# A change to a kernel

A Trainium2 kernel in Tile. Each change is traced through the code before it is run; then its result is given, and at the end why.

## The inputs

From the reference program:

~~~python
D_MODEL = 2048
BATCH = 1
SEQ = 512
DEPTH = 2
MEM_TOKENS = 256
EPS = 1e-6
ROPE_THETA = 10000.0
Q_BLOCK = 128
MLA_HEADS = D_MODEL // 256
QK_NOPE_DIM = 128
QK_ROPE_DIM = 64
QK_HEAD_DIM = QK_NOPE_DIM + QK_ROPE_DIM
V_HEAD_DIM = 128
Q_LORA_RANK = D_MODEL // 4
KV_LORA_RANK = D_MODEL // 8
MLA_WIDTH = MLA_HEADS * V_HEAD_DIM
CONV_WIDTH = D_MODEL // 4
CONV_K = 3
MEM_HEADS = 4
MEM_HEAD_DIM = D_MODEL // 16
MEM_WIDTH = MEM_HEADS * MEM_HEAD_DIM
MIX_WIDTH = MLA_WIDTH + CONV_WIDTH + MEM_WIDTH
IN_SPLITS = (Q_LORA_RANK, KV_LORA_RANK, QK_ROPE_DIM, CONV_WIDTH, CONV_WIDTH, CONV_WIDTH, MEM_WIDTH, MIX_WIDTH)
IN_COLS = Q_LORA_RANK + KV_LORA_RANK + QK_ROPE_DIM + 3 * CONV_WIDTH + MEM_WIDTH + MIX_WIDTH
kernel_name = "hybrid_mla_shortconv_memory_encoder"
_drawn_inputs = setup_inputs
def setup_inputs(seed: int = 0) -> dict:
    key = jax.random.key(seed)
    ks = jax.random.split(key, 16)
    f32 = jnp.float32
    def w(k, shape, fan_in):
        return jax.random.normal(k, shape, f32) * (fan_in ** -0.5)
    def gain(k, shape):
        return 1.0 + 0.02 * jax.random.normal(k, shape, f32)
    x = jax.random.normal(ks[0], (BATCH, SEQ, D_MODEL), f32)
    mem = jax.random.normal(ks[1], (BATCH, MEM_TOKENS, D_MODEL), f32)
    offset = jax.random.randint(ks[2], (BATCH, 1), 0, 4096, dtype=jnp.int32)
    positions = (offset + jnp.arange(SEQ, dtype=jnp.int32)[None, :]).astype(jnp.int32)
    return {
        "x": x,
        "mem": mem,
        "positions": positions,
        "pre_norm_g": gain(ks[3], (DEPTH, D_MODEL)),
        "w_in": w(ks[4], (DEPTH, D_MODEL, IN_COLS), D_MODEL),
        "q_norm_g": gain(ks[5], (DEPTH, Q_LORA_RANK)),
        "w_uq": w(ks[6], (DEPTH, Q_LORA_RANK, MLA_HEADS * QK_HEAD_DIM), Q_LORA_RANK),
        "kv_norm_g": gain(ks[7], (DEPTH, KV_LORA_RANK)),
        "w_ukv": w(ks[8], (DEPTH, KV_LORA_RANK, MLA_HEADS * (QK_NOPE_DIM + V_HEAD_DIM)), KV_LORA_RANK),
        "conv_w": w(ks[9], (DEPTH, CONV_K, CONV_WIDTH), CONV_K),
        "mem_norm_g": gain(ks[10], (DEPTH, D_MODEL)),
        "w_mk": w(ks[11], (DEPTH, D_MODEL, MEM_WIDTH), D_MODEL),
        "w_mv": w(ks[12], (DEPTH, D_MODEL, MEM_WIDTH), D_MODEL),
        "w_o": w(ks[13], (DEPTH, MIX_WIDTH, D_MODEL), MIX_WIDTH),
        "post_norm_g": gain(ks[14], (DEPTH, D_MODEL)),
    }
def setup_inputs(seed=0):
    import zlib
    import numpy as np
    out = dict(_drawn_inputs(seed))
    spreads = {}
    factors = {'q_norm_g': 8.0, 'kv_norm_g': 8.0, 'mem_norm_g': 8.0}
    for name, (base, spread) in spreads.items():
        noise = np.random.default_rng([zlib.crc32(name.encode()), seed]).standard_normal(out[name].shape)
        drawn = base * np.exp(spread * noise) if base else spread * noise
        out[name] = __import__('jax').numpy.asarray(drawn.astype(out[name].dtype))
    for name, factor in factors.items():
        out[name] = (out[name] * factor).astype(out[name].dtype)
    return out
~~~

## The kernel

This version passes the check below. Parts that the changes do not touch are left out, as marked.

~~~python
import concourse.bass as bass
import concourse.tile as tile
from concourse import mybir
from concourse.masks import make_identity
F32 = mybir.dt.float32
F32R = mybir.dt.float32r
I32 = mybir.dt.int32
AF = mybir.ActivationFunctionType
ALU = mybir.AluOpType
AX = mybir.AxisListType
P = 128
D = 2048
# ... lines 13 to 17 left out
NOPE = 128
# ... lines 19 to 26 left out
SC_MEM = 128 ** -0.5
# ... lines 28 to 34 left out
def inv_two_pi_parts(n, bits=12):
# ... lines 36 to 39 left out
    for _ in range(n):
# ... lines 41 to 52 left out
class Unit:
    def __init__(self, key, loads=(), more=None, plus=None, alloc=None, gain=None, keep=None, other=None):
        self.key = key
        self.loads = loads
        self.more = more
# ... lines 58 to 63 left out
class Program:
    def __init__(self, nc, raw, hi, lo, ahead=2, loads_ahead=6, more_ahead=5):
        self.nc = nc
        self.pools = raw, hi, lo
# ... lines 68 to 79 left out
    def add(self, fn, units=(), room=0.0, ahead=None):
        self.steps.append((list(units), fn, room, self.ahead if ahead is None else ahead))
    def defer(self, cost, fn):
        self.queue.append((cost, fn))
    def until(self, there):
        if not there():
            while not there():
                self.queue.pop(0)[1]()
            self.flush()
    def settle(self):
        while self.queue:
            self.queue.pop(0)[1]()
        self.flush()
    def run(self):
        nc = self.nc
        raw, hip, lop = self.pools
        seq = [u for us, *_ in self.steps for u in us]
# ... lines 97 to 101 left out
        after = {a: b for cs in users.values() for a, b in zip(cs, cs[1:])}
        first_more = [c for c, u in enumerate(seq) if u.more is not None and users[u.key][0] == c]
# ... lines 104 to 116 left out
                if u.loads:
                    t = raw.tile([P, 1024], F32, tag="raw", name=f"wr{len(tiles)}")
                    off = 0
                    for src in u.loads:
                        off = move(nc.sync, t, off, src)
                    tiles[u.key] = t[:, :off]
                if u.plus is not None:
                    t = raw.tile([P, 1024], F32, tag="raw", name=f"wr{len(tiles)}")
                    off = move(nc.sync, t, 0, u.plus)
                    tiles[at["load"]] = t[:, :off]
                    if u.keep is not None:
                        tiles[u.keep] = t[:, :off]
                at["load"] += 1
                if u.behind is not None:
                    u.behind()
        def more(c):
            u = seq[c]
            move(nc.gpsimd, tiles[u.key], 0, u.more, accum_op=ALU.add)
        self.load = load
        late = []
        def flush():
            while late:
# ... lines 139 to 145 stand in the diff
        def meet(key):
            if any(e[2:] == (key,) for e in late):
                flush()
        self.flush, self.later, self.meet = flush, later, meet
        def prep(upto):
            while at["prep"] < min(upto, len(seq)):
                c = at["prep"]
                load(c + 1)
                while first_more and first_more[0] <= c + self.more_ahead:
                    load(first_more[0] + 1)
                    more(first_more.pop(0))
                u = seq[c]
                src = tiles[u.key]
                if any(e[0] == u.key for e in late):
                    flush()
                if u.plus is not None:
                    nc.vector.tensor_tensor(src, src, tiles[c], op=ALU.add)
                if u.other is not None:
                    nc.vector.tensor_tensor(src, src, tiles[u.other], op=ALU.add)
                at["prep"] += 1
                n = src.shape[-1]
                if u.alloc is None:
                    hi = hip.tile([P, 1024], F32R, tag="wh", name=f"wh{c}")
                    lo = lop.tile([P, 1024], F32R, tag="wl", name=f"wl{c}")
                else:
                    hi, lo = u.alloc()
                outs[c] = (hi[:, :n], lo[:, :n])
                if u.gain is None:
                    nc.scalar.copy(hi[:, :n], src)
                    flush()
                    def rest(c=c, n=n, src=src, hi=hi, lo=lo):
                        nc.vector.tensor_tensor(lo[:, :n], src, hi[:, :n].bitcast(F32), op=ALU.subtract)
                        if c in after and seq[after[c]].more is not None:
                            more(after[c])
                    late.append((u.key, rest))
                    if not self.lag:
                        flush()
                else:
                    flush()
                    for k, g in enumerate(u.gain()):
                        h = slice(k * (n // 2), (k + 1) * (n // 2))
                        nc.scalar.activation(hi[:, h], src[:, h], AF.Copy, scale=g)
                        nc.vector.scalar_tensor_tensor(lo[:, h], src[:, h], g, hi[:, h].bitcast(F32),
                                                       op0=ALU.mult, op1=ALU.subtract)
# ... lines 190 to 192 left out
        for units, fn, room, ahead in self.steps:
            n = len(units)
            if n:
# ... lines 196 to 199 left out
                flush()
# ... lines 201 to 208 left out
        flush()
def encoder(tc, x, mem, positions, pre_norm_g, w_in, q_norm_g, w_uq, kv_norm_g, w_ukv, conv_w,
# ... lines 211 to 220 left out
    hi_p = pool("hi", bufs=3, reuse_waits="tile")
    lo_p = pool("lo", bufs=3, reuse_waits="tile")
    piece = pool("piece", bufs=PIECES, reuse_waits="tile")
    slabs = pool("slabs", bufs=SLABS, reuse_waits="tile")
    banks = pool("banks", bufs=8, space=bass.MemoryType.PSUM)
    dram = pool("dram", space=bass.MemoryType.DRAM)
    pr = Program(nc, raw_p, hi_p, lo_p)
    add = pr.add
    G = {}
    n_id = [0]
    def nm(s):
        n_id[0] += 1
        return f"{s}_{n_id[0]}"
    def bank(name="ps", dt=F32):
        return banks.tile([P, 512], dt, tag="bank", name=nm(name))
    def slab(name, dt=F32):
        return slabs.tile([P, D], dt, tag="slab", name=nm(name))
    def scrap(name, w=512, dt=F32):
        return piece.tile([P, 512], dt, tag="piece", name=nm(name))[:, :w]
    def small(w=1, tag="st"):
        return stat.tile([P, w], F32, tag=tag, name=nm(tag))
    def mm3(ps, a, b, first, last, **kw):
        (ah, al), (bh, bl) = a, b
        nc.tensor.matmul(ps, ah, bh, start=first, stop=False, **kw)
        nc.tensor.matmul(ps, ah, bl, start=False, stop=False, **kw)
        nc.tensor.matmul(ps, al, bh, start=False, stop=last, **kw)
# ... lines 247 to 255 stand in the diff
        r = small(w, "r")
        nc.gpsimd.tensor_tensor(r, ms, G["mhalf"][:, :w], op=ALU.pow)
        return r
    def row(t, src):
        nc.sync.dma_start(t, src.partition_broadcast(P))
    def setup():
        ident = scrap("ident", P)
        make_identity(nc, ident)
        identr = const.tile([P, P], F32R, name="identr")
        nc.vector.tensor_copy(identr, ident)
        mhalf = const.tile([P, 4], F32, name="mhalf")
        nc.gpsimd.memset(mhalf, -0.5)
        G.update(ident=identr.bitcast(F32), identr=identr, mhalf=mhalf, junk=const.tile([P, 512], mybir.dt.bfloat16, name="junk"))
        rows = scrap("rows", P)[:KT * 2 * depth + 18 * depth]
        n = KT * depth
        nc.scalar.dma_start(rows[:n], pre_norm_g.rearrange("l (k p) -> (l k) p", p=P))
        nc.scalar.dma_start(rows[n:2 * n], mem_norm_g.rearrange("l (k p) -> (l k) p", p=P))
        m = 2 * n + 12 * depth
        nc.scalar.dma_start(rows[2 * n:m], conv_w.rearrange("l k (c p) -> (l k c) p", p=P))
        nc.sync.dma_start(rows[m:m + 4 * depth], q_norm_g.rearrange("l (k p) -> (l k) p", p=P))
        nc.sync.dma_start(rows[m + 4 * depth:], kv_norm_g.rearrange("l (k p) -> (l k) p", p=P))
        G["rows"] = rows
# ... lines 278 to 282 left out
        ps = bank("cps")
# ... lines 284 to 298 left out
    def tables():
        n = NT * HALF
        v = {}
        def begin():
# ... lines 303 to 310 left out
            nc.vector.tensor_tensor(a2, ang, v["a1"].bitcast(F32), op=ALU.subtract)
            v["ti"] = scrap("rti", n, I32)
            nc.vector.memset(tot, 0.0)
        def term(hi, part):
            def g():
                a2, f, tot = (v["scr"][:, i, :] for i in (1, 3, 4))
                a = v["a1"].bitcast(F32) if hi else a2
                nc.vector.tensor_scalar_mul(v["ti"], a, part)
                nc.vector.scalar_tensor_tensor(f, a, part, v["ti"], op0=ALU.mult, op1=ALU.subtract)
                nc.vector.tensor_tensor(tot, tot, f, op=ALU.add)
            return g
        def wave(shift):
            def g():
# ... lines 324 to 331 left out
                nc.vector.tensor_scalar(f, f, MAGIC, None, op0=ALU.subtract)
                nc.vector.tensor_tensor(f, src, f, op=ALU.subtract)
# ... lines 334 to 345 left out
        for k in range(4, -1, -1):
            for hi in (False, True):
                pr.defer(0.8, term(hi, parts[k]))
# ... lines 349 to 351 left out
    class Left:
# ... lines 353 to 355 left out
        def split(self, name, p, src):
            t = self.ops[name, p] = slab(f"{name}{p}", F32R)
            c = src.shape[-1]
            hi, lo = (t[:, o:o + 1024].rearrange("p (k c) -> p k c", c=c) for o in (0, 1024))
            nc.scalar.copy(hi, src)
            pr.later(lambda: nc.vector.tensor_tensor(lo, src, hi.bitcast(F32), op=ALU.subtract), (name, p))
# ... lines 362 to 369 left out
    def combine(left, p, a11, a12, a21, a22):
        def put_off(fn, *args, **kw):
            def f():
                pr.flush()
# ... lines 374 to 377 left out
        put_off(nc.vector.tensor_tensor, a22, a22, a21, op=ALU.subtract)
        split("S1", a22)
        put_off(nc.vector.scalar_tensor_tensor, a22, a22, -1.0, a11, op0=ALU.mult, op1=ALU.subtract)
# ... lines 381 to 383 left out
        put_off(nc.vector.tensor_tensor, a21, a11, a21, op=ALU.subtract)
# ... lines 385 to 390 left out
    def group(left, key, w, block, slot, passes, final, hold=None, by_two=False):
        bk = {}
        apart = passes is HEAD or passes is FIRST
        def unit(q, c):
            def of(name, *loads, more=None, plus=None, alloc=None, **kw):
                return Unit((key, name, c), [block(h, j, c) for h, j in loads],
                            None if more is None else block(*more, c), None if plus is None else block(*plus, c), alloc,
# ... lines 398 to 404 left out
            if q == "P5":
                if passes is FIRST:
                    return of("T", (0, 0), more=(0, 1))
                return of("T", *([(0, 0)] if apart else []), plus=(0, 1))
            return {"P6": lambda: of("T", more=(1, 1)), "P4": lambda: of("T", more=(1, 0), alloc=hold),
# ... lines 410 to 412 left out
        def ended(q, tt):
            ps = bk[q][tt][:, :w]
            s = {(i, j): slot(i, j, tt) for i in range(2) for j in range(2)}
            if q == "P1":
                if apart:
                    nc.scalar.copy(s[1, 0], ps)
                elif passes is STEADY:
                    nc.scalar.copy(s[0, 0], ps)
# ... lines 421 to 423 left out
            elif q == "P2":
                if passes is SECOND or passes is FOUR:
                    nc.scalar.copy(s[0, 0], ps)
# ... lines 427 to 429 left out
            elif q == "P5":
                if apart:
                    plus(s[1, 1], s[1, 0], ps)
                else:
                    nc.scalar.copy(s[1, 1], ps)
            elif q == "P6":
                plus(s[1, 1], s[1, 1], ps)
                if passes is FOUR:
                    nc.vector.tensor_tensor(s[0, 1], bk["P3"][tt][:, :w], s[1, 1], op=ALU.subtract)
                    final(0, 1, tt)
            elif q == "P3" and passes is not FOUR:
                nc.vector.tensor_tensor(s[0, 1], ps, s[1, 1], op=ALU.subtract)
                final(0, 1, tt)
            elif q == "P7":
                nc.vector.scalar_tensor_tensor(s[1, 1], ps, -1.0, s[1, 1], op0=ALU.mult, op1=ALU.subtract)
# ... lines 445 to 447 left out
                else:
                    nc.scalar.copy(s[1, 0], ps)
# ... lines 450 to 459 left out
        def products(q, c, tt, ops):
            hi, lo = (a.rearrange("p (j c) -> p j c", j=2) for a in ops)
# ... lines 462 to 464 left out
            for j in range(2):
                mm3(bk[q][tt][:, :w], left.stationary(LEFT[q], 2 * c + j, tt), (hi[:, j, :], lo[:, j, :]),
                    c == 0 and j == 0 and not chained, c == 3 and j == 1, **({"skip_group_check": True} if chained else {}))
        def step(q, c):
            def f(*ops):
                if c == 0:
                    banks_for(q)
                for tt in range(2):
                    products(q, c, tt, ops[0])
                    if c == 3:
                        pr.flush()
# ... lines 476 to 485 left out
        def piece_of(q, tt, c):
            def f(*ops):
# ... lines 488 to 492 left out
                if c == 3:
                    pr.flush()
# ... lines 495 to 526 left out
    def transpose_rows(l, t, src, quarters=range(4), on=None):
# ... lines 528 to 531 left out
        for q in quarters:
# ... lines 533 to 535 left out
            if (on or (nc.vector if t < 2 else nc.scalar)) is nc.vector:
                nc.vector.tensor_tensor(hT[:, 4 * q:4 * q + 4, :], ps.rearrange("p (j c) -> p j c", j=4),
                                        g[:, 4 * q:4 * q + 4, :].broadcast_to([P, 4, P]), op=ALU.mult)
# ... lines 539 to 564 left out
    def projection(l):
# ... lines 566 to 570 left out
        C = {}
        def own(*names):
            def f():
                for n in names:
                    C[n] = slab(n).rearrange("p (t c) -> p t c", t=NT)
            return f
        def slot_of(a, b):
            return lambda i, j, tt: C[(a, b)[j]][:, 2 * i + tt, :]
        def fin_u(i, j, tt):
            t = 2 * i + tt
            key = "u", t
            C[key] = C.get(key, 0) + 1
            if C[key] == 2:
                nc.vector.tensor_tensor(C["gc"][:, t, :], C["gc"][:, t, :], C["xi"][:, t, :], op=ALU.mult)
        def fin_g(i, j, tt):
            t = 2 * i + tt
            key = "g", t
            C[key] = C.get(key, 0) + 1
            if j == 1:
                nc.scalar.activation(C["gg"][:, t, :], C["gg"][:, t, :], AF.Silu)
            if C[key] == 2:
                nc.vector.tensor_tensor(C["gb"][:, t, :], C["gb"][:, t, :], C["gg"][:, t, :], op=ALU.mult)
        def own_lat():
            two = [slab("lat") for _ in range(2)]
            C["lat"] = [two[t // 2][:, (t % 2) * 1024:(t % 2) * 1024 + 832] for t in range(NT)]
        lat = lambda i, j, tt: C["lat"][2 * i + tt][:, j * 416:(j + 1) * 416]
        skip = lambda i, j, tt: None
        L = G["left"]
        gs = [
            group(L, (l, 0), 512, block((O_GC, O_XI), 512), slot_of("gc", "xi"), HEAD if l else FIRST, fin_u,
                  by_two=l == 0),
            group(L, (l, 1), 512, block((O_GB, O_G + 1024), 512), slot_of("gb", "gg"), HEAD, fin_g),
            group(L, (l, 2), 512, block((O_G + 1536, O_QM), 512), slot_of("gm", "qm"), STEADY, skip),
            group(L, (l, 3), 416, block((0, 416), 416), lat, STEADY, skip),
            group(L, (l, 4), 512, block((O_G, O_G + 512), 512), slot_of("ga0", "ga1"), STEADY, skip),
        ]
        owns = [own("gc", "xi"), own("gb", "gg"), own("gm", "qm"), own_lat, own("ga0", "ga1")]
        return C, gs, owns
# ... lines 609 to 612 left out
    def mem_factor(t):
        def f():
            ssq = small(NT, "ssq4")
            for k in range(4):
                nc.scalar.activation(G["junk"], G[f"mraw{t}"][:, k * 512:(k + 1) * 512], AF.Square,
                                     accum_out=ssq[:, k:k + 1])
            tot = small(1, "tot2")
            nc.vector.tensor_reduce(tot, ssq, axis=AX.X, op=ALU.add)
            G[f"mr{t}"] = rsqrt_mean(tot, D)
        return f
    def mem_rows(t):
        def f():
            xt = G[f"mhs{t}"] = G.pop(f"mraw{t}")
            if t == 0:
                nc.scalar.activation(xt, xt, AF.Copy, scale=G[f"mr{t}"])
            else:
                for h in range(2):
                    cs = slice(h * 1024, (h + 1) * 1024)
                    nc.vector.tensor_scalar_mul(xt[:, cs], xt[:, cs], G[f"mr{t}"])
        return f
    def mem_turn(q):
        if q % 4 == 0:
            G.setdefault("mT", []).append((slab("mH", F32R), slab("mL", F32R)))
        ps = bank("mps")
        for j in range(2):
            for t in range(2):
                kt = 2 * q + j
# ... lines 640 to 648 stand in the diff
        t = slab(("mH", "mL")[i % 2], F32R)
        nc.gpsimd.dma_start(t, G["mTd"][i])
        if i % 2 == 0:
            G["mT half"] = t
        else:
            G.setdefault("mT", []).append((G.pop("mT half"), t))
    def mem_kt(kt, sl=slice(None)):
        return tuple(t.rearrange("p (k c) -> p k c", c=256)[:, kt % 8, sl] for t in G["mT"][kt // 8])
    def mem_steps(l):
        def unit(name, w, kp):
            return Unit((name, l, kp), [w[kp * 256:(kp + 1) * 256, :].rearrange("(a p) c -> p a c", p=P)],
                        gain=lambda: [G[f"gm_{l}"][:, 2 * kp + a:2 * kp + a + 1] for a in range(2)])
        def keys(kp):
            def f(wk):
                if kp == 0:
                    two = [bank("mk") for _ in range(2)]
                    G["mk"] = [two[i // 2][:, (i % 2) * MT:(i % 2 + 1) * MT] for i in range(4)]
                    G["mv"] = [bank("mv") for _ in range(2)]
                kh, kl = (a.rearrange("p (j c) -> p j c", j=2) for a in wk)
                for i in range(4):
                    for j in range(2):
                        mm3(G["mk"][i], (kh[:, j, i * P:(i + 1) * P], kl[:, j, i * P:(i + 1) * P]),
                            mem_kt(2 * kp + j), kp == 0 and j == 0 and i % 2 == 0, kp == 7 and j == 1,
                            skip_group_check=True)
                if kp == 7:
                    km = G["Km"] = slab("Km", F32R).rearrange("p (s i c) -> p s i c", s=2, i=4)
                    for i in range(4):
                        split_to(km[:, 0, i, :], km[:, 1, i, :], G["mk"][i])
            return f
        def values(kp):
            def f(wv):
                vh, vl = (a.rearrange("p (j c) -> p j c", j=2) for a in wv)
                for t in range(2):
                    for j in range(2):
                        mm3(G["mv"][t], mem_kt(2 * kp + j, slice(t * P, (t + 1) * P)), (vh[:, j, :], vl[:, j, :]),
                            kp == 0 and j == 0, kp == 7 and j == 1)
                if kp < 7:
                    return
                vm = G["Vm"] = slab("Vm", F32R).rearrange("p (s t c) -> p s t c", s=2, t=2)
                for t in range(2):
                    split_to(vm[:, 0, t, :], vm[:, 1, t, :], G["mv"][t])
                G.pop("mT")
                if l > 0:
                    for n in ("Km", "Vm"):
                        d = G[n + "d"] = dram.tile([P, D], F32, name=f"{n}d{l}")
                        nc.gpsimd.dma_start(d, G.pop(n).rearrange("p a b c -> p (a b c)").bitcast(F32))
            return f
        return [s for kp in range(8) for s in ((keys(kp), [unit("mk", w_mk[l], kp)], 0.8),
                                               (values(kp), [unit("mv", w_mv[l], kp)], 0.8))]
# ... lines 698 to 703 left out
        ps = bank("tps")
# ... lines 705 to 709 left out
            G["ys"][k] = slab("y").rearrange("p (j c) -> p j c", j=4)
        return G["ys"][k]
    def gate_turn(j, view, c):
        def f():
            ps = turn4(view, c)
            nc.scalar.activation(y_slab(j // 4)[:, j % 4, :], ps, AF.Silu)
        return f
    def conv_turn(l, c, C):
        def f():
            u = turn4(lambda t: C["gc"][:, t, :], c)
            y, w = y_slab(2)[:, c, :], G[f"cw{l}"]
            nc.vector.tensor_scalar_mul(y, u, w[:, 1, c:c + 1])
            nc.vector.scalar_tensor_tensor(y[:, 1:], u[:, :S - 1], w[:, 0, c:c + 1], y[:, 1:], op0=ALU.mult, op1=ALU.add)
            nc.vector.scalar_tensor_tensor(y[:, :S - 1], u[:, 1:], w[:, 2, c:c + 1], y[:, :S - 1],
                                           op0=ALU.mult, op1=ALU.add)
            g = turn4(lambda t: C["gb"][:, t, :], c)
            nc.vector.tensor_tensor(y, y, g, op=ALU.mult)
        return f
    def qm_turn(j, C):
        def f():
            if j == 0:
                G["Qm"] = tuple(slab(n, F32R).rearrange("p (i c) -> p i c", i=4) for n in ("QmH", "QmL"))
# ... lines 732 to 739 stand in the diff
        ssq = small(NT, "ssq4")
        for t, v in enumerate(views):
            nc.scalar.activation(junk, v, AF.Square, accum_out=ssq[:, t:t + 1])
        r = rsqrt_mean(ssq, n, NT)
        if by:
            nc.gpsimd.tensor_scalar(r, r, by, None, op0=ALU.mult)
        for t, v in enumerate(views):
            nc.vector.tensor_scalar_mul(v, v, r[:, t:t + 1])
    def latents_begin(l, C):
        G["q"] = [v[:, :QR_] for v in C["lat"]]
        G["kv"] = [v[:, O_KV:O_KV + KVR] for v in C["lat"]]
        normalise(G["q"], QR_, SC_MLA)
        normalise(G["kv"], KVR)
    def k_rope(C):
        v = {}
        def turned(t):
            if t == 0:
                v["m"] = scrap("kpm").rearrange("p (b t s i) -> p b t s i", b=2, t=NT, s=2)
            m1, m2 = v["m"][:, 0], v["m"][:, 1]
            kp = C["lat"][t][:, O_PE:O_PE + ROPE].rearrange("p (s i) -> p s i", s=2)
            nc.vector.tensor_tensor(m1[:, t], kp, G["cos2"][:, t], op=ALU.mult)
            for s in range(2):
                nc.vector.tensor_tensor(m2[:, t, s, :], kp[:, 1 - s, :], G["sin2"][:, t, s, :], op=ALU.mult)
        def ends():
            m1, m2 = v["m"][:, 0], v["m"][:, 1]
            nc.vector.tensor_tensor(m1, m1, m2, op=ALU.add)
            k_rope_split(m1)
        for t in range(NT):
            pr.defer(0.8, lambda t=t: turned(t))
        pr.defer(1.2, ends)
    def k_rope_split(m1):
# ... lines 771 to 773 left out
        for d in range(2):
            nc.scalar.copy(krA[:, :, d, :], kr)
        for d in range(2):
            nc.vector.tensor_tensor(krB[:, :, d, :], kr, krA[:, :, d, :].bitcast(F32), op=ALU.subtract)
        G["kr"] = krA, krB
    def k_rope_turn():
        pr.until(lambda: "kr" in G)
        kab = slab("KAB", F32R)
        for n, src in enumerate(G["kr"]):
            ps = bank("krps", F32R)
            for t in range(NT):
                nc.tensor.transpose(ps[:, t * P:(t + 1) * P], src[:, t].rearrange("p d i -> p (d i)"), G["identr"])
            nc.scalar.copy(kab[:, n * S:(n + 1) * S], ps.bitcast(F32))
        G.pop("kr")
        G["KA"], G["KB"] = kab[:, :S], kab[:, S:2 * S]
    def latent_turn(l, tag, j):
        def f():
            if j == 0:
                if tag == "cq":
                    G["cq"] = tuple(slab(n, F32R).rearrange("p (k c) -> p k c", c=S) for n in ("cqH", "cqL"))
                else:
                    both = slab("ckv", F32R).rearrange("p (s k c) -> p s k c", s=2, k=2)
                    G["ckv"] = both[:, 0], both[:, 1]
            views = G["q" if tag == "cq" else "kv"]
            ps = turn4(lambda t: views[t], j)
# ... lines 799 to 806 stand in the diff
        st = {}
        def keep():
            if "w" not in st:
                st["w"] = slab("qrH", F32R), slab("qrL", F32R)
                return tuple(t[:, :1024] for t in st["w"])
            return tuple(t[:, 1024:] for t in st["w"])
        units = [Unit(("qr", l, kp), [wl[:, 2 * kp + a, :, NOPE:] for a in range(2)], alloc=keep) for kp in range(2)]
        def products(t):
            def f(*ch):
                cH, cL = G["cq"]
                hi, lo = (a.rearrange("p (j c) -> p j c", j=4) for a in st["w"])
                ps = st["ps", t] = bank("qr")
                sl = slice(t * P, (t + 1) * P)
                for k in range(4):
                    mm3(ps, (cH[:, k, sl], cL[:, k, sl]), (hi[:, k, :], lo[:, k, :]), k == 0, k == 3)
            return f
        def rotate(t, sc):
            q8 = st.pop(("ps", t)).rearrange("p (h s i) -> p h s i", h=HEADS, s=2)
            m1 = sc[:, :512].rearrange("p (h s i) -> p h s i", h=HEADS, s=2)
            m2 = sc[:, 512:].rearrange("p (h s i) -> p h s i", h=HEADS, s=2)
            cos, sin = G["cos2"][:, t], G["sin2"][:, t]
            for s in range(2):
                nc.vector.tensor_tensor(m1[:, :, s, :], q8[:, :, s, :],
                                        cos[:, s:s + 1, :].broadcast_to([P, HEADS, HALF]), op=ALU.mult)
                nc.vector.tensor_tensor(m2[:, :, s, :], q8[:, :, 1 - s, :],
                                        sin[:, s:s + 1, :].broadcast_to([P, HEADS, HALF]), op=ALU.mult)
            nc.vector.tensor_tensor(m1, m1, m2, op=ALU.add)
            return m1.rearrange("p h s i -> p h (s i)")
        def rot(t):
            def g():
# ... lines 837 to 849 stand in the diff
                    for h in range(4):
                        nc.tensor.transpose(pt[:, h * P:(h + 1) * P], qs[:, 4 * g4 + h].rearrange("p s i -> p (s i)"),
                                            G["identr"])
                    nc.scalar.copy(G["QR"][g4][:, :, t * P:(t + 1) * P],
                                   pt.bitcast(F32).rearrange("p (h c) -> p h c", h=4))
            return g
        return [[(products(t), units if t == 0 else []), (rot(t), [])] for t in range(NT)], [(turn(t), []) for t in range(NT)]
    def qkv_steps(l, pair, st):
        wl = w_uq[l].rearrange("(a p) (h c) -> p a h c", p=P, c=NOPE + ROPE)
        qu = Unit(("uq", l, pair), [wl[:, :, 2 * pair + i, :NOPE] for i in range(2)])
        ku = Unit(("ukv", l, pair), [w_ukv[l].rearrange("(a p) c -> p a c", p=P)[:, :, pair * 512:(pair + 1) * 512]])
        def two(name):
            return slab(name, F32R).rearrange("p (s i c) -> p s i c", s=2, i=2)
        def fq(i):
            def g(*ch):
                if ch:
                    st["qw"] = ch[0]
                    st["Q"] = two("Q")
                hi, lo = (a[:, i * 512:(i + 1) * 512].rearrange("p (j c) -> p j c", j=4) for a in st["qw"])
                cH, cL = G["cq"]
                ps = bank("qps")
                for j in range(4):
                    mm3(ps, (hi[:, j, :], lo[:, j, :]), (cH[:, j, :], cL[:, j, :]), j == 0, j == 3)
                split_to(st["Q"][:, 0, i, :], st["Q"][:, 1, i, :], ps)
            return g
        def fk(i):
            def g(*ch):
# ... lines 877 to 879 left out
                hi, lo = st["kw"]
                cH, cL = G["ckv"]
                ps = bank("kps")
                for j in range(2):
                    mm3(ps, (hi[:, j, i * 256:i * 256 + P], lo[:, j, i * 256:i * 256 + P]),
                        (cH[:, j, :], cL[:, j, :]), j == 0, j == 1)
                split_to(st["K"][:, 0, i, :], st["K"][:, 1, i, :], ps)
            return g
        def fv(b):
            def g():
                if b == 0:
                    st["V"] = slab("V", F32R).rearrange("p (s k c) -> p s k c", s=2, k=NT)
                hi, lo = (a.rearrange("p j (h c) -> p j h c", h=2)[:, :, :, NOPE:] for a in st["kw"])
                cH, cL = G["ckv"]
                ps = bank("vps")
                for i in range(2):
                    sl = slice((2 * b + i) * P, (2 * b + i + 1) * P)
                    for j in range(2):
                        mm3(ps[:, i * 256:(i + 1) * 256].rearrange("p (h c) -> p h c", h=2),
                            (cH[:, j, sl], cL[:, j, sl]), (hi[:, j], lo[:, j]), j == 0, j == 1)
                p3 = ps.rearrange("p (i c) -> p i c", i=2)
                split_to(st["V"][:, 0, 2 * b:2 * b + 2, :], st["V"][:, 1, 2 * b:2 * b + 2, :], p3)
            return g
        return [(fq(0), [qu]), (fq(1), []), (fk(0), [ku]), (fk(1), []), (fv(0), []), (fv(1), [])]
    def head_iters(j, rope, src, keys):
        kts = keys // P
        st = {}
        def score(t):
            def g():
                QH, QL, KH, KL = src()[0]
                sl = slice(t * P, (t + 1) * P)
                ps = bank("sc")[:, :keys]
                mm3(ps, (QH[:, sl], QL[:, sl]), (KH, KL), True, rope is None)
                if rope is not None:
                    q = G["QR"][rope // 4][:, rope % 4, sl]
# ... lines 915 to 926 left out
        def trans(t):
            def g():
# ... lines 929 to 934 left out
                sl = slice((t % 2) * P, (t % 2 + 1) * P)
                split_to(st["PT"][:, 0, :kts, sl], st["PT"][:, 1, :kts, sl], ps.rearrange("p (k c) -> p k c", k=kts))
                st["PT", t // 2] = st["PT"]
            return g
        def av(b):
            def g():
# ... lines 941 to 947 left out
                if b == 1:
                    y = G["ys"][j // 4][:, j % 4, :]
                    nc.vector.tensor_tensor(y, st["o"], y, op=ALU.mult)
# ... lines 951 to 960 left out
        def src():
            Q, K, V = G["Qm"], G["Km"], G["Vm"]
            ds = slice(i * P, (i + 1) * P)
            return ((Q[0][:, i], Q[1][:, i], K[:, 0, i], K[:, 1, i]),
                    (lambda k: V[:, 0, k, ds], lambda k: V[:, 1, k, ds]))
        return head_iters(12 + i, None, src, MT)
    def pipeline(its, between):
        n = len(its)
        for k in range(max(n + 6, max(between) + 1)):
            if k < n:
                add(*its[k][0])
            for s in between.get(k, ()):
                add(*s)
            if 0 <= k - 3 < n:
                add(its[k - 3][1])
            if 0 <= k - 5 < n and its[k - 5][2]:
                add(its[k - 5][2])
    def spread(n, steps, start=0.0):
        out = {}
        for k, s in enumerate(steps):
            out.setdefault(int(n * start + k * n * (1 - start) / len(steps)), []).append(s)
        return out
# ... lines 983 to 1003 stand in the diff
                put([(g, []) for g in gates[2 * t:2 * t + 2]], rope[t])
            put(turns[:1])
        sts = [{} for _ in range(4)]
        qkv = qkv_steps(l, 0, sts[0])
        its = [it for i in range(4) for it in mem_head(i)]
        m = len(its)
        between = spread(m, qkv)
        for k, s in enumerate(turns[3:] if l == 0 else turns[1:]):
            between[k] = between.get(k, []) + [s]
        for pair in range(4):
            for i in range(2):
                its += mla_head(2 * pair + i, sts[pair])
            nxt = tail if pair == 3 else spread(6 if pair == 2 else 8, qkv_steps(l, pair + 1, sts[pair + 1]))
            if pair == 2:
# ... lines 1018 to 1025 stand in the diff
        a, b = ys[p], ys[2 + p]
        return a[:, :, :256], b[:, :, :256], a[:, :, 256:], b[:, :, 256:]
    def out_proj(l):
        last = l == depth - 1
        st = {"n": [0] * NT, "og": {}, "ssq": {}}
        def og(t):
            if t not in st["og"]:
                st["og"][t] = slab("og")
                st["ssq"][t] = small(4, f"ssqo{t}")
            return st["og"][t]
        def gains(g):
            def f():
                for j in range(2):
                    st["g", g, j] = scrap("g2")
                    nc.gpsimd.dma_start(st["g", g, j], post_norm_g[l, (2 * g + j) * 512:(2 * g + j + 1) * 512]
                                        .partition_broadcast(P))
            return f
        def block(g):
            def f(h, j, c):
                r = h * 1024 + c * 256
                k = (2 * g + j) * 512
                return w_o[l, r:r + 256, k:k + 512].rearrange("(a p) c -> p a c", p=P)
            return f
        def slot(g):
            return lambda i, j, tt: og(2 * i + tt)[:, (2 * g + j) * 512:(2 * g + j + 1) * 512]
        def fin(g):
            def f(i, j, tt):
                t, k = 2 * i + tt, 2 * g + j
                cs = slice(k * 512, (k + 1) * 512)
                def scale():
                    o = st["og"][t][:, cs]
                    nc.scalar.activation(G["junk"], o, AF.Square, accum_out=st["ssq"][t][:, k:k + 1])
                    if last and t == NT - 1 and k == 2:
                        st["o2"] = scrap("o2")
                        nc.vector.tensor_tensor(st["o2"], o, st["g", g, j], op=ALU.mult)
                    else:
                        nc.vector.tensor_tensor(o, o, st["g", g, j], op=ALU.mult)
# ... lines 1063 to 1082 left out
    def residual(l, st, t):
# ... lines 1084 to 1089 left out
        def part(c, n=1024):
# ... lines 1091 to 1093 left out
            nc.vector.scalar_tensor_tensor(xt[:, cs], o, st["r", t], xt[:, cs], op0=ALU.mult, op1=ALU.add)
# ... lines 1095 to 1121 left out
        ps = bank("warm")
        for k in range(n):
            nc.tensor.transpose(ps[:, (k % 4) * P:(k % 4 + 1) * P], G["ident"], G["ident"])
    def put(*passes):
        for steps in passes:
            for s in steps:
                add(*s)
    def weave(steps, extra, every):
        out, extra = [], list(extra)
        for k, s in enumerate(steps):
            out.append(s)
            if (k + 1) % every == 0 and extra:
                out.append(extra.pop(0))
        return out + extra
    written = ExitStack()
    def in_order(on):
        def f():
            pr.flush()
            pr.lag = on
            if on:
                written.enter_context(tc.manual_schedule(
                    engines={mybir.EngineType.DVE, mybir.EngineType.Activation}))
            else:
                written.close()
        return f
# ... lines 1147 to 1151 left out
        add(lambda t=t: first_load(t))
        add(lambda t=t: first_factor(t))
# ... lines 1154 to 1162 left out
    for l in range(depth):
        G["left"] = L = Left(True)
        C, gs, owns = projection(l)
        def use(L=L):
            G["left"] = L
# ... lines 1168 to 1184 left out
        else:
            ms = mem_steps(l)
            put(ms[:1])
# ... lines 1188 to 1190 left out
            put(ms[1:2])
            add(next_rows(0))
            put(ms[2:3])
            add(use)
            side = {0: next_factor(1), 1: next_rows(1), 3: next_factor(2), 5: next_rows(2), 7: next_factor(3),
                    9: next_rows(3)}
            ms = [(f, u, 0.3 if k < 11 else 1.0) for k, (f, u, _) in enumerate(ms)]
            for n in range(16):
# ... lines 1199 to 1204 left out
                put(ms[n + 3:n + 4])
                if n in side:
                    add(side[n])
        (a, b), (a1, b1) = gs[0][:2], gs[1][:2]
        add(owns[0])
        if l == 0:
            put(a[:1])
# ... lines 1212 to 1218 left out
            put(a[1:], b[:1])
            add(turn[2])
            add(lambda: right_half(0))
            put(b[1:3])
            add(turn[3])
            add(lambda: right_half(1))
            put(b[3:])
        else:
            put(a, b)
            add(in_order(False))
        add(owns[1])
        if l == 0:
            add(positions_load)
        put(a1, b1)
        if l == 0:
            add(tables)
        put(*gs[0][2:], *gs[1][2:])
        add(owns[2])
        put(gs[2][0])
        conv = [(conv_turn(l, c, C), []) for c in range(4)]
        put(weave(gs[2][1] + gs[2][2], conv, 2), *gs[2][3:])
        add(owns[3])
        put(*gs[3])
        add(owns[4])
        g4 = [s for steps in gs[4] for s in steps]
        put(g4[:4])
        add(lambda l=l, C=C: latents_begin(l, C))
        put(g4[4:8])
        if l > 0:
            add(lambda C=C: k_rope(C))
        put(g4[8:16])
        if l == 0:
            add(mem_load)
# ... lines 1252 to 1263 stand in the diff
        def low(p):
            return lambda: G["left"].split("A12", p, G["ys"][2 + p][:, :, :256])
        def use_y(Y=Y):
            G["left"] = Y
        def sums(p):
            def f():
                a, b = G["ys"][p], G["ys"][2 + p]
                left = G["left"]
                pr.defer(1.2, lambda: left.split("A11", p, a[:, :, :256]))
                pr.defer(1.2, lambda: left.split("A22", p, b[:, :, 256:]))
                combine(left, p, a[:, :, :256], b[:, :, :256], a[:, :, 256:], b[:, :, 256:])
            return f
        last_pair = {0: [(sums(0), []), g0[0][0]], 1: [g0[0][1]], 2: [g0[0][2]], 3: [g0[0][3]],
                     4: [g1[0][0]], 5: [g1[0][1]], 6: [g1[0][2]], 7: [g1[0][3]]}
        def route(l=l):
            if l == depth - 1:
                G["src"], G["dst"] = G["dst"], out[0]
            else:
                G["src"], G["dst"] = x[0], dram.tile([S, D], F32, name="xs")
        add(route)
        mixer(l, C, gates, {6: [(use_y, []), (low(0), [])], 7: [(low(1), [])]}, last_pair, [(f, []) for f in lat])
        add(sums(1))
        add(gains(0))
        put(*g0[1:])
# ... lines 1288 to 1291 left out
        add(in_order(True))
        put(g1[1], g1[2][:14])
# ... lines 1294 to 1296 left out
        put(g1[2][14:], g1[3])
        if l + 1 == depth:
            add(pr.settle)
            add(in_order(False))
# ... lines 1301 to 1321 left out
~~~

## The check

Each version is built for the chip and then run in the instruction-level simulator with its race detector on. The run must end, and the outputs must be finite and agree with the reference within bounds. A version can fail by a data race, a semaphore race, a deadlock, NaN or inf, wrong values, a read of memory that it has not written, or a refusal by the build. The simulator fills memory that was never written with NaN and refuses most reads of bytes that still belong to an earlier tile. Tile gives a tile its slot at its first write; tiles of one tag take their slots in the order in which the code first writes them, while other ready work may be reordered; a deadlock over slots is found when the kernel is built. The race detector takes semaphore waits and drains, with what follows from them, as order. Queue order serves between TensorE's matmuls and transposes, except in the row-tile case below; on another engine it does not order a compute instruction's write after an earlier compute instruction's read, whatever the distance. It also counts as data races, when nothing orders them, two engines on one PSUM bank and 32-partition quadrant, reads included; two matmuls from different row tiles of one tiling mode into one bank and quadrant; and two Pool instructions in which different Q7 cores both read or both write the same 16 partitions, the cores being counted from each operand's start partition. A wait on an engine's compute instruction covers its earlier compute instructions. Most reads of SBUF or PSUM bytes last written under another tensor's name are refused, padding included.

## Change 1, to the kernel above

~~~diff
--- before.py
+++ after.py
@@ -139,7 +139,6 @@
                 late.pop(0)[1]()
         def later(fn, key=None):
             if self.lag:
-                flush()
                 late.append((None, fn, key))
             else:
                 fn()
@@ -247,9 +246,6 @@
     def split_to(hi, lo, src):
         nc.scalar.copy(hi, src)
         nc.vector.tensor_tensor(lo, src, hi.bitcast(F32), op=ALU.subtract)
-    def split_later(hi, lo, src):
-        nc.scalar.copy(hi, src)
-        pr.later(lambda: nc.vector.tensor_tensor(lo, src, hi.bitcast(F32), op=ALU.subtract))
     def rsqrt_mean(ssq, n, w=1):
         ms = small(w, "ms")
         nc.gpsimd.tensor_scalar(ms, ssq, 1.0 / n, EPS, op0=ALU.mult, op1=ALU.add)
@@ -640,9 +636,8 @@
                 nc.tensor.transpose(ps[:, (2 * j + t) * P:(2 * j + t + 1) * P],
                                     G[f"mhs{t}"][:, kt * P:(kt + 1) * P], G["ident"])
         sl = slice((q % 4) * 512, (q % 4 + 1) * 512)
-        split_later(G["mT"][-1][0][:, sl], G["mT"][-1][1][:, sl], ps)
+        split_to(G["mT"][-1][0][:, sl], G["mT"][-1][1][:, sl], ps)
         if q % 4 == 3 and depth > 1:
-            pr.flush()
             for i in range(2):
                 nc.gpsimd.dma_start(G["mTd"][2 * (q // 4) + i], G["mT"][-1][i].bitcast(F32))
     def mem_reload(i):
@@ -732,8 +727,7 @@
             ps = turn4(lambda t: C["qm"][:, t, :], j)
             hi, lo = G["Qm"][0][:, j, :], G["Qm"][1][:, j, :]
             nc.scalar.activation(hi, ps, AF.Copy, scale=SC_MEM)
-            pr.later(lambda: nc.vector.scalar_tensor_tensor(lo, ps, SC_MEM, hi.bitcast(F32), op0=ALU.mult,
-                                                            op1=ALU.subtract))
+            nc.vector.scalar_tensor_tensor(lo, ps, SC_MEM, hi.bitcast(F32), op0=ALU.mult, op1=ALU.subtract)
         return f
     def normalise(views, n, by=None):
         junk = scrap("junk", n)
@@ -799,8 +793,7 @@
             H, L = G[tag]
             g = G[f"{tag}{l}"][:, j:j + 1]
             nc.scalar.activation(H[:, j, :], ps, AF.Copy, scale=g)
-            pr.later(lambda: nc.vector.scalar_tensor_tensor(L[:, j, :], ps, g, H[:, j, :].bitcast(F32), op0=ALU.mult,
-                                                            op1=ALU.subtract))
+            nc.vector.scalar_tensor_tensor(L[:, j, :], ps, g, H[:, j, :].bitcast(F32), op0=ALU.mult, op1=ALU.subtract)
         return f
     def q_rope_steps(l):
         wl = w_uq[l].rearrange("(a p) (h c) -> p a h c", p=P, c=NOPE + ROPE)
@@ -837,13 +830,12 @@
                 mr = rotate(t, raw_p.tile([P, 1024], F32, tag="raw", name=nm("rm")))
                 qs = st["qs", t] = raw_p.tile([P, 1024], F32R, tag="raw", name=nm("qs")).rearrange(
                     "p (h s i) -> p h s i", h=HEADS, s=2)
-                split_later(qs[:, :, 0, :], qs[:, :, 1, :], mr)
+                split_to(qs[:, :, 0, :], qs[:, :, 1, :], mr)
             return g
         def turn(t):
             def g():
                 if t == 0:
                     G["QR"] = [slab("QR", F32R).rearrange("p (h c) -> p h c", c=S) for _ in range(2)]
-                pr.flush()
                 qs = st.pop(("qs", t))
                 for g4 in range(2):
                     pt = bank("qrt", F32R)
@@ -983,21 +975,25 @@
     def mixer(l, C, gates, pair2, tail, lat):
         rope, turns = q_rope_steps(l)
         if l == 0:
-            ms = [(f, u, 1.0) for f, u, _ in mem_steps(l)]
-            add(lambda: k_rope(C))
-            for q in range(8):
-                add(lambda q=q: mem_turn(q))
-                put(lat[q:q + 1])
-                add(gates[q])
-                if q:
-                    put(ms[2 * q - 2:2 * q - 1])
-                if q == 5:
+            ms = [(f, u, 0.8) for f, u, _ in mem_steps(l)]
+            side = lat + [(g, []) for g in gates]
+            add(lambda: mem_turn(0))
+            put(side[:2])
+            add(lambda: mem_turn(1))
+            put(side[2:3])
+            side = side[3:]
+            for k in range(12):
+                put(ms[k:k + 1])
+                if k % 2 and k < 11:
+                    add(lambda k=k: mem_turn(k // 2 + 2))
+                put(side[:2 - k % 2])
+                side = side[2 - k % 2:]
+                if k == 1:
+                    add(lambda: k_rope(C))
+                if k == 9:
                     add(k_rope_turn)
-                if q > 5:
-                    put(rope[q - 6], turns[q - 7:q - 6])
-                if q:
-                    put(ms[2 * q - 1:2 * q])
-            put(rope[2], turns[1:2], ms[14:15], rope[3], turns[2:3], ms[15:])
+            put(side, rope[0], ms[12:13], rope[1], turns[:1], ms[13:14], rope[2], turns[1:2], ms[14:15], rope[3],
+                turns[2:3], ms[15:])
         else:
             add(mem_fetch)
             for t in range(NT):
@@ -1018,8 +1014,6 @@
                 nxt.update(pair2)
             for k, v in nxt.items():
                 between[m + 8 * pair + k] = v
-        if l == 0:
-            add(in_order(False))
         pipeline(its, between)
     def y_blocks(p):
         ys = G["ys"]
@@ -1252,12 +1246,12 @@
             G["mTd"] = dram.tile([4, P, D], F32, name="mTd")
         lat = [latent_turn(l, "cq", j) for j in range(4)] + [latent_turn(l, "ckv", j) for j in range(2)] + [k_rope_turn] * (l > 0)
         gm = lambda t, C=C: C["gm"][:, t, :]
-        more = [(f, []) for f in [gate_turn(12 + j, gm, j) for j in range(4)] + [qm_turn(j, C) for j in range(4)] +
-                (lat if l else [mem_factor(0), mem_factor(1), mem_rows(0), mem_rows(1)])]
+        lat = [gate_turn(12 + j, gm, j) for j in range(4)] + [qm_turn(j, C) for j in range(4)] + lat
         if l == 0:
-            add(in_order(True))
-        put(weave(g4[16:], more[:11], 1))
-        put(more[11:])
+            put(weave(g4[16:], [(f, []) for f in (mem_factor(0), mem_factor(1), mem_rows(0), mem_rows(1))], 2))
+        else:
+            put(weave(g4[16:], [(f, []) for f in lat[:11]], 1))
+            put([(f, []) for f in lat[11:]])
         gates = [gate_turn(j, lambda t, C=C, j=j: C["ga0" if j < 4 else "ga1"][:, t, :], j % 4) for j in range(8)]
         G["left"] = Y = Left(False)
         g0, g1, gains, fetch = out_proj(l)
~~~

### Trace

1. The diff, in order.
 - `later`: the `flush()` before `late.append` goes, so `late` may hold several entries while `self.lag` is set.
 - `split_later` is deleted. `mem_turn` and `rot` now call `split_to` (bank "mps", slabs mH/mL; raw tiles rm/qs).
 - `mem_turn` loses the `pr.flush()` before the stores of `G["mT"]` to `G["mTd"]`; `turn` in `q_rope_steps` loses its `pr.flush()`.
 - `qm_turn` and `latent_turn` emit the low half at once (banks from `turn4`, slabs Qm, cq, ckv).
 - `mixer`, l == 0: new order of `mem_turn`, `ms`, gates, `lat`, `k_rope`, rope and turns; room is 0.8 instead of 1.0.
 - `in_order(False)` before `pipeline` and `in_order(True)` before the tail of `g4` go, both for l == 0.
 - `lat` now holds the four gate turns and four qm turns as well. For l == 0 only the four mem factor/rows steps are woven into `g4[16:]`.

2. `later` without the flush. Could a postponed subtraction read a source already overwritten? The remaining lag region opens at `add(in_order(True))` before `put(g1[1], ...)` and ends at the next layer's `add(in_order(False))`, or after `pr.settle` in the last layer. The callers left in print are those in `Left.split`, with key `(name, p)`. `flush` pops with `late.pop(0)`, in FIFO order, so several entries keep their order. In `combine`, the printed part of `put_off` starts its function with `pr.flush()`, so `split("S1", a22)` is completed before the next `put_off` rewrites a22. A consumer can call `meet(key)`, which tests `e[2:] == (key,)`; entries `(u.key, rest)` give `()` and do not match, which is right. Lines 362 to 369, where the stationary side may call it, are left out. No fault shows in print.

3. `split_later` to `split_to`. Is any use of the old name left? The printed users were `mem_turn` and `rot`, and both are rewritten. `split_to` writes hi on ScalarE, then lo on VectorE from the same source. In `mem_turn` the source is PSUM bank "mps": ScalarE reads it, then VectorE reads it together with hi. The second waits on hi, which the first writes, so the two engines do not meet on the bank. VectorE takes one PSUM input (`src`) and one SBUF input (`hi`), within the limit of one that the Trainium skill's PSUM page gives. The same holds for `qm_turn` (`ps`, `hi`) and `latent_turn`.

4. The removed flushes. In `mem_turn`, both `G["mT"][-1]` halves are now written by instructions emitted before the `dma_start`, since `split_to` defers nothing. In `turn`, `st["qs", t]` is fully emitted by `rot(t)`. `turn(0)` follows rope[1], `turn(1)` follows rope[2], `turn(2)` follows rope[3], and `turn(3)` comes through `turns[3:]` in `between`. All follow their own `rot`. Closed.

5. The mem rows. `mem_factor(0)`, `mem_factor(1)`, `mem_rows(0)`, `mem_rows(1)` go in by `weave(g4[16:], ..., 2)`; any left over are appended by `return out + extra`. They run before `mixer`, so `G["mhs0"]` and `G["mhs1"]` exist at `mem_turn(0)`. Closed.

6. The side list. For l == 0 `lat` has 4 gate turns, 4 qm turns, 4 cq and 2 ckv, which is 14, and the 8 gates make 22. `side[:2]` and `side[2:3]` take 3, leaving 19. Each trip takes `2 - k % 2`: twelve trips take 18, and `put(side, ...)` adds the last one. Every side step runs once. cq is complete well before `rope[0]`, and ckv before the first `fk`. `k_rope` at k = 1 comes before `k_rope_turn` at k = 9, which also has `pr.until`. Closed.

7. The `ms` list has 16 steps: `ms[2*kp]` is `keys(kp)` and `ms[2*kp+1]` is `values(kp)`. The loop places ms[0] to ms[11]; the final `put` places ms[12:13], ms[13:14], ms[14:15], ms[15:]. All sixteen appear once.

8. Do the transposes keep ahead of these? `mem_turn(q)` covers `kt = 2 * q + j` for j in 0 and 1. Its output goes to columns `(q % 4) * 512` to `(q % 4 + 1) * 512` of the current mH/mL slabs, a new pair being made when `q % 4 == 0`. `mem_kt(kt)` reads `G["mT"][kt // 8]` at index `kt % 8` of blocks 256 wide. `keys(kp)` and `values(kp)` use kt = 2*kp and 2*kp + 1, so kp needs q = kp. kp runs 0 to 7, so q must run 0 to 7, as the old loop `for q in range(8)` did.

9. The new calls: `mem_turn(0)` and `mem_turn(1)` before the loop. Inside, `if k % 2 and k < 11: add(lambda k=k: mem_turn(k // 2 + 2))`.
 - k = 0: none; ms[0] uses q = 0.
 - k = 1: 1 // 2 + 2 = 2.
 - k = 3: 3. This one ends the first slab pair and stores mTd[0] and mTd[1].
 - k = 5: 4, which makes the second pair and fills columns 0 to 511.
 - k = 7: 5, columns 512 to 1023.
 - k = 9: 6, columns 1024 to 1535.
 - k = 11: `k < 11` is false, so nothing; k // 2 + 2 would have been 7.
 After the loop, `put(side, rope[0], ms[12:13], ...)` contains no `mem_turn`, and `range(12)` stops at 11. Does the last `side` entry supply it? No: that is `gates[7]`, a gate turn. So `mem_turn(7)` is never called in layer 0.

10. The consequence. ms[14] is `keys(7)`: it calls `mem_kt(14)` and `mem_kt(15)`, that is `G["mT"][1]`, indices 6 and 7, columns 1536 to 2047 of both slabs. Steps 8 and 9 show that only columns 0 to 1535 of these two slabs have a writer. Could anything else fill the rest? `mem_reload` writes whole slabs, but from `G["mTd"]`, and belongs to layer 1's path; the printed layer 0 code makes the pair only in `mem_turn`. So `mm3` in `keys(7)` reads slab bytes never written under the name mH or mL. By then the slab pool has been in use for many tiles, so the bytes most likely belong to an earlier slab; otherwise they are NaN. The simulator refuses the former, and the latter is a read of unwritten memory too. `values(7)` repeats it.

11. A second consequence: the stores of mTd[2] and mTd[3] sit under `q % 4 == 3`, and q = 7 is the only call that would make them for `q // 4 == 1`. `mem_reload(2)` and `mem_reload(3)` would then load DRAM never written. This comes later than step 10.

12. The other places, briefly. Dropping the manual schedule returns VectorE and ScalarE order to Tile, which tracks the dependences. `lat` in layer 1 keeps its order: `lat[:11]` woven and `lat[11:]` after, the same items as the old `more`; `mixer` for l > 0 does not use its `lat` argument. The size of the slab pool (SLABS) is in lines left out, so its count cannot be formed; the missing call adds no tile.

13. Weighing. The missing `mem_turn(7)` holds on every schedule, since no instruction writes those columns. Nothing printed points to an earlier build refusal or a deadlock. The forecast is that the run stops at the matmuls of `keys(7)` in layer 0, on a read of slab columns 1536 to 2047 that the new tile has not written.

Verdict before the run: it reads memory that it has not written, or goes out of bounds (chance of passing: 3 in 100).

### Result

The version read memory that it had not written, or went out of bounds.

~~~text
RuntimeError: Attempt to read data for sbuf tensor mH_182_3577 (id: 511) accessed memory that's potentially conflicting with
  - S31_76_900 (line 236, 
~~~

## Trying a fix

Step 10 found this fault. The reader is the `mm3` of `keys(7)`. The tensor `mH_182_3577` is the second mH slab, whose columns 1536 to 2047 still belong to an earlier tile, `S31_76_900`. The message is cut after "line 236,". A repair must supply `mem_turn(7)` before `ms[14]`.

~~~diff
--- before.py
+++ after.py
@@ -985,5 +985,5 @@
             for k in range(12):
                 put(ms[k:k + 1])
-                if k % 2 and k < 11:
+                if k % 2:
                     add(lambda k=k: mem_turn(k // 2 + 2))
                 put(side[:2 - k % 2])
~~~

At k = 11 the loop now calls `mem_turn(7)`, since 11 // 2 + 2 is 7. Columns 1536 to 2047 are then written before `ms[14]`, and mTd[2] and mTd[3] are stored. No tile is added to the slab tag, but the `mhs` rows live longer, past the slab KAB and the second y slab. With SLABS left out, a deadlock over slots is the main risk; the one more "mps" bank is released quickly. Chance of passing: 84 in 100.

The patched version passed the check.

The pass confirms that the only missing writer was `mem_turn(7)` and that the longer-lived `mhs` rows cause no deadlock over slots; the patched version was not run on a chip. The patch cures the fault, adds no wait as such and gives up nothing of the change. No other printed place needs mending. The message names neither `keys(7)` nor the columns; both are read from the code.

## Why change 1 failed

The deciding rule is the check's own: most reads of bytes last written under another tensor's name are refused, and this matmul's read is one of them. Before the change, `for q in range(8)` called `mem_turn(q)` for every q, and `ms[14]` was put only after that loop, so each block had its writer ahead of its reader. By the code a chip would be harmed too: nothing would stop it from using an earlier slab's stale numbers in place of the last 256 features of the memory rows in layer 0.

The trace in hindsight. The trace reached the cause: step 9 ran k through 11 and found `mem_turn(7)` absent, and step 10 tied that to the columns read. Steps 9 and 10 are the deciding ones, and they hold. The result settles step 10's alternative: the bytes belonged to an earlier slab and were not NaN. The second consequence, in step 11, is real in the code but was not reached; the patched version lacks it, since q = 7 satisfies `q % 4 == 3`. Step 2 left the callers of `meet` open, and step 12 the slab count; the patched version shares those lines, and the dropped manual schedule that step 12 judged harmless, and passes. Step 10's placing of `mem_reload` in layer 1 rested partly on left-out lines.

To carry over. When a plain loop is rewritten as a prologue plus a guarded call inside another loop, list every index the new form produces, and match the list against the blocks that later readers use.
